# A change to a kernel

A Trainium2 kernel in Tile. Each change is traced through the code before it is run; then its result is given, and at the end why.

## The inputs

From the reference program:

~~~python
D_MODEL = 1024
BATCH = 1
SEQ = 256
DEPTH = 1
LA_HEADS = 4
LA_DK = 128
LA_DV = 128
LA_QK = LA_HEADS * LA_DK
LA_V = LA_HEADS * LA_DV
CONV_K = 4
CHUNK = 64
DIFF_HEADS = 4
DIFF_DH = 64
DIFF_DV = 2 * DIFF_DH
DIFF_QK = DIFF_HEADS * 2 * DIFF_DH
DIFF_V = DIFF_HEADS * DIFF_DV
Q_BLOCK = 128
NUM_BUCKETS = 32
MAX_DISTANCE = 128
D_MIX = LA_V + DIFF_V
SPLIT_SIZES = [3 * LA_QK if False else 2 * LA_QK + LA_V, LA_V, LA_HEADS, LA_HEADS, DIFF_QK, DIFF_QK, DIFF_V]
SPLIT_IDX = [int(s) for s in np.cumsum(SPLIT_SIZES)[:-1]]
IN_DIM = int(sum(SPLIT_SIZES))
LA_CONV_DIM = 2 * LA_QK + LA_V
D_FF = -(-(8 * D_MODEL // 3) // 256) * 256
NORM_EPS = 1e-6
GLA_HEADS = 4
GLA_DK = 64
GLA_DV = 128
GLA_LOWRANK = 16
GLA_TAU = 16.0
GLA_CHUNK = 64
MOBA_HEADS = 8
MOBA_DH = 64
MOBA_BLOCK = 256
MOBA_TOPK = 3
MOBA_QCHUNK = 128
REL_BUCKETS = 32
REL_MAX_DIST = 128
MEM_LEN = 256
MEM_HEADS = 4
MEM_DH = 128
N_GROUPS = 4
EXPERTS_PER_GROUP = 8
N_EXPERTS = N_GROUPS * EXPERTS_PER_GROUP
def setup_inputs(seed=0):
    out = dict(first_inputs(seed))
    for name, value in second_inputs(seed + 1).items():
        if name != "x":
            out[name + "_2"] = value
    return out
def setup_inputs(seed=0):
    import zlib
    import numpy as np
    out = dict(_drawn_inputs(seed))
    spreads = {}
    factors = {'lambda_q2': 2.771,
     'lambda_k2': 6.929,
     'g_mem_2': 7.671,
     'g_mix_2': 2.674,
     'g_gla_head_2': 3.499,
     'g_cross_2': 6.492,
     'b_router_group_2': 21.424,
     'b_router_expert_2': 57.512,
     'g_final_2': 8.049,
     'g_moe_2': 8.0}
    for name, (base, spread) in spreads.items():
        noise = np.random.default_rng([zlib.crc32(name.encode()), seed]).standard_normal(out[name].shape)
        drawn = base * np.exp(spread * noise) if base else spread * noise
        out[name] = __import__('jax').numpy.asarray(drawn.astype(out[name].dtype))
    for name, factor in factors.items():
        out[name] = (out[name] * factor).astype(out[name].dtype)
    return out
~~~

## The kernel

This version passes the check below. Parts that the changes do not touch are left out, as marked.

~~~python
import math
from contextlib import ExitStack
import numpy as np
import concourse.bass as bass
import concourse.tile as tile
from concourse import mybir
import concourse._compat as _compat
def _quiet(msg, *args, **kwargs):
    pass
_compat.warn_once_per_call_stack = _quiet
_compat.log.warn_once_per_call_stack = _quiet
F32 = mybir.dt.float32
# ... lines 13 to 19 left out
T, D = 256, 1024
NEG = -1.0e30
DFF = 2816
NE, DE = 32, 512
# ... lines 24 to 46 left out
    q, d = s % 64, np.arange(64)[None, :]
    same = (s // 64) == (c // 64)
    P = Pack()
    P.add("ident", np.eye(128, dtype=f))
    P.add("iota", np.broadcast_to(1 + np.arange(CAP), (128, CAP)).astype(f))
    P.add("tri", ((s <= c) & same).astype(f))
    P.add("blk", same.astype(f))
    P.add("half", np.concatenate([s // 64 == j for j in range(2)], 1).astype(f))
    P.add("tri64", (q <= d).astype(f))
    P.add("negm64", np.where(q <= d, 0.0, NEG).astype(f))
    lv = []
    for l in range(6):
        b = 1 << l
        lv.append((d // (2 * b) == q // (2 * b)) & ((d // b) % 2 == 1) & ((q // b) % 2 == 0))
    P.add("lv", np.stack(lv, 1).astype(f))
    P.add("strict", (s < c).astype(f))
    P.add("rev8", np.broadcast_to(8 - np.arange(8), (128, 8)).astype(f))
    return P
def onehot_strip():
    bk = t5_buckets()
    oh = np.zeros((33, 384), np.float32)
    for n in range(384):
        rel = min(n - 127, 255)
        oh[bk[rel] if rel >= 0 else 32, n] = 1.0 if rel >= 0 else NEG
    return oh
def colmajor(v):
    v = np.asarray(v)
    return v.reshape(-1, 128).T
def pack_small(I):
    g = lambda n: np.asarray(I[n])
    P = Pack()
    P.add("attn_norm", colmajor(g("attn_norm_w")[0]))
    P.add("ffn_norm", colmajor(g("ffn_norm_w")[0]))
    P.add("g_mix", colmajor(g("g_mix_2")[0]))
    P.add("g_cross", colmajor(g("g_cross_2")[0]))
    P.add("g_moe", colmajor(g("g_moe_2")[0]))
    P.add("g_mem", colmajor(g("g_mem_2")))
    P.add("conv", g("conv_w")[0].reshape(4, 12, 128).transpose(2, 1, 0))
    P.add("la_norm", g("la_norm_w")[0].reshape(128, 1))
    P.add("diff_norm", g("diff_norm_w")[0].reshape(128, 1))
    P.add("gla_norm", g("g_gla_head_2")[0].T)
    P.add("lam_q", np.stack([g("lambda_q1")[0], g("lambda_q2")[0]], 1))
    P.add("lam_k", np.stack([g("lambda_k1")[0], g("lambda_k2")[0]], 1))
    P.add("a_log", np.broadcast_to(g("a_log")[0], (128, 4)))
    P.add("dt_bias", np.broadcast_to(g("dt_bias")[0], (128, 4)))
    ba = np.zeros((1024, 8), np.float32)
    ba[:] = g("w_in")[0][:, 2048:2056]
    P.add("w_ba", ba.reshape(8, 128, 8).transpose(1, 0, 2))
    P.add("w_alr", g("w_in_2")[0][:, 1536:1552].reshape(8, 128, 16).transpose(1, 0, 2))
    P.add("w_alpha", np.concatenate([g("w_alpha_up_2")[0], g("b_alpha_2")[0][None]], 0))
    rb = np.concatenate([g("rel_bias"), g("rel_bias_2")], 1)
    P.add("rel_bias", np.concatenate([rb, np.ones((1, 12), np.float32)], 0))
    wr = np.concatenate([g("w_router_group_2")[0], g("w_router_expert_2")[0]], 1)
    P.add("w_rt", wr.reshape(8, 128, 36).transpose(1, 0, 2))
    P.add("b_rt", np.broadcast_to(np.concatenate([g("b_router_group_2")[0], g("b_router_expert_2")[0]]), (128, 36)))
    P.add("final_norm", colmajor(g("final_norm_w")))
    return P
RD = D ** -0.5
MEM = ((0, 1), (2,), (3,))
ORDER = ("k", "q", "v", "z", "dq", "dk", "dv")
TABLE = {AF.Exp: 0, AF.Ln: 1, AF.Silu: 2, AF.Sigmoid: 3}
TICK = 3413.0
WARM = 0.0
NS1 = 178
NWARM = 18
NKEEP = 5
NAFT = 1
NC1 = 128 + CAP
# ... lines 115 to 123 stand in the diff
           ("vector", "gpsimd"): 155, ("scalar", "gpsimd"): 170, ("gpsimd", "gpsimd"): 95}
    def __init__(self):
        self.free = dict.fromkeys(("tensor", "vector", "scalar", "gpsimd", "sync"), 0.0)
        self.dma, self.step = 0.0, 0.0
        self.tick, self.full, self.cols, self.recent = 0, False, 0.0, []
        self.table = None
        self.wr, self.rd = {}, {}
    def cost(self, eng, op, out, ins):
        n = 1
        for s in out.shape[1:]:
            n *= s
        if eng == "tensor":
            if op == "transpose":
                return max(56, 0.85 * n)
            m = ins[0].shape[-1]
            if ins[0].dtype == F32R:
                return max(109, 0.4225 * n)
            if m == 64:
                return max(80, n) if ins[0].shape[0] == 64 else max(110, 0.95 * n)
            return max(110 if m < 64 else 214, 1.68 * n)
        if n == 1 or op == "tensor_reduce":
            n = 1
            for s in ins[0].shape[1:] if ins else ():
                n *= s
        if eng == "scalar":
            return 0.714 * n + 150
        if eng == "vector":
            return n / 0.96 + (130 if any(i.space == PSUM for i in ins) else 65)
        return 0.84 * n + 36 if op == "memset" else 2.1 * n + 150
    def clock(self, t, c, n):
        k = int((t + c) / TICK)
        if k > self.tick:
            self.full = k == self.tick + 1 and self.cols >= 3300
            self.tick, self.cols = k, 0.0
        self.cols += n
        self.recent = [(a, b) for a, b in self.recent if a > t - TICK] + [(t, n)]
        return c if self.full else 2 * c
    def warm(self):
        t = self.free["tensor"]
        return sum(b for a, b in self.recent if a > t - TICK) >= WARM
    def at(self, ap, eng):
        t, e = self.wr.get(ap.tensor.name, (0.0, eng))
        return t + self.LAT.get((e, eng), 60 if e != eng else 0)
    def note(self, eng, op, args, kw):
        isap = lambda v: hasattr(v, "tensor") and hasattr(v, "ap")
        out = args[0]
        ins = [a for a in (*args[1:], *kw.values()) if isap(a)]
        t = self.free[eng]
        if op == "activation" and args[2] in TABLE and TABLE[args[2]] != self.table:
            t += 1283
            self.table = TABLE[args[2]]
        if op == "dma_start" and eng == "sync":
            t = max(t, self.dma)
        outs = [out] + [o for o in (kw.get("accum_out"),) if o is not None]
        if op == "tensor_tensor_reduce":
            outs.append(ins.pop())
        for a in ins:
            t = max(t, self.at(a, eng))
            if a.space == PSUM:
                t = max([t] + [e + 130 for o, e in self.rd.get(a.tensor.name, {}).items() if o != eng])
        for o in outs:
            t = max([t] + [e + (100 if n != eng else 0) for n, e in self.rd.get(o.tensor.name, {}).items()])
        if op == "dma_start":
            n = out.nbytes() / 360.0
            if eng == "sync":
                self.dma = self.free[eng] = t + n
            else:
                self.free[eng] = t + 1000
# ... lines 192 to 222 left out
class Stream:
    def __init__(self, K, plan):
# ... lines 225 to 234 left out
        self.after = lambda: None
        self.raw = [K.raw.tile([128, 2048], F32, name=f"wr{i}") for i in range(RAW)]
        self.hl = [[K.hl.tile([128, 1024], F32R, name=f"w{c}{i}") for c in "hl"] for i in range(HLB)]
    def load(self, upto=RAW):
        while self.loaded < len(self.units) and self.loaded < self.freed + upto:
            src, k, n = self.units[self.loaded]
            w = self.raw[self.loaded % RAW].rearrange("p (k n) -> p k n", n=n)
            src = src.rearrange("(k p) n -> p k n", p=128)
            step = k if self.loaded else k // 2
            for i in range(0, k, step):
                self.K.nc.sync.dma_start(w[:, i:i + step], src[:, i:i + step])
            self.loaded += 1
            self.after()
    def split(self):
# ... lines 249 to 252 left out
        if last:
            self.freed += 1
            self.load()
# ... lines 256 to 272 left out
    def next(self, name):
# ... lines 274 to 278 left out
        _, _, _, kk, n, _ = self.pieces[i]
        hi, lo = (w.rearrange("p (k n) -> p k n", n=n) for w in self.hl[i % HLB])
        return hi, lo, kk
class Experts:
    def __init__(self, K, pool):
        self.K, self.slots, self.units, self.n, self.early = K, [], {}, 0, True
        gu = [[(2 * p + j, q) for q in range(4) for j in range(2)] for p in range(NE // 2)]
        dn = [[(2 * p + j, 4 + q) for q in range(2) for j in range(2)] for p in range(NE // 2)]
        last = dn[-2][:2] + dn[-1][:2] + dn[-2][2:] + dn[-1][2:]
        dn[-2:] = last[:0], last
        self.order = gu[0] + [u for p in range(NE // 2) for u in (gu[p + 1] if p + 1 < NE // 2 else []) + dn[p]]
        self.more(pool, range(NRE))
    def more(self, pool, order):
        new = [pool.tile([128, 2048], F32, name=f"wm{i}") for i in range(len(order))]
        self.slots += [new[i] for i in order]
    def fetch(self, slot, e, q, cut=False):
        nc, I = self.K.nc, self.K.I
        one = (lambda w: w[0, e]) if isinstance(e, int) else (lambda w: w[0, e, :, :].rearrange("o k n -> (o k) n"))
        kp = lambda a: a.rearrange("(k p) n -> p k n", p=128)
        if q < 4:
            w = slot.rearrange("p (k c n) -> p k c n", k=2, c=2)
            for c, name in enumerate(("w_exp_gate_2", "w_exp_up_2")):
                nc.sync.dma_start(w[:, :, c], kp(one(I[name])[q * 256:(q + 1) * 256, :]))
        else:
            w = slot.rearrange("p (k n) -> p k n", k=4)
            src = kp(one(I["w_exp_down_2"])[:, (q - 4) * 512:(q - 3) * 512])
            if cut:
                return w, src
            nc.sync.dma_start(w, src)
        return w
    def load(self, upto):
        upto = min(upto, len(self.slots)) if self.early else upto
        while self.n < min(upto, len(self.order) - 2):
            self.units[self.order[self.n]] = self.fetch(self.slot(self.n), *self.order[self.n])
            self.n += 1
        if self.n == len(self.order) - 2 and upto >= len(self.order):
            two = [self.fetch(self.slot(self.n + i), *self.order[self.n + i], True) for i in range(2)]
            for k in range(0, 4):
                for w, src in two:
                    self.K.nc.sync.dma_start(w[:, k:k + 1], src[:, k:k + 1])
            for i, (w, _) in enumerate(two):
                self.units[self.order[self.n + i]] = w
            self.n += 2
    def slot(self, i):
        return self.slots[i % len(self.slots)]
class Trans:
# ... lines 325 to 329 left out
    def make(self):
        if self.h is None:
            self.h, self.l = ([self.pool.tile([128, 2, T], F32R, name=self.name + c, tag="g") for _ in range(self.n // 2)]
# ... lines 333 to 336 left out
    def rbc(self, n=2):
        return self.rb[:, None, :].to_broadcast([128, n, T])
# ... lines 339 to 342 left out
class K:
# ... lines 344 to 383 left out
    def drive(self, chains, until=None):
        until = until or chains
        chains = list(chains)
        while not all(c.done for c in until):
            chains = [c for c in chains if not c.done]
            self.jobs = [c for c in self.jobs if not c.done]
            self.S.pump()
# ... lines 391 to 401 left out
    def take(self, n=1):
        while len(self.freeb) < n:
            yield (n,)
        b = [self.freeb.pop(0) for _ in range(n)]
# ... lines 406 to 413 left out
    def job_ws(self, name, x, nk, evac, *deps):
# ... lines 415 to 418 left out
        while k < nk:
            yield from x.need(k)
            yield self.S.when()
            hi, lo, kk = self.S.next(name)
# ... lines 423 to 438 left out
    def job_as(self, name, x, nk, evac, *deps):
# ... lines 440 to 443 left out
        while k < nk:
            yield from x.need(k)
            yield self.S.when()
            hi, lo, kk = self.S.next(name)
# ... lines 448 to 463 left out
    def job_out(self, name, x, ss, first, second, done):
# ... lines 465 to 468 left out
        for half in range(2):
# ... lines 470 to 472 left out
            for n in range(2):
                k = 4 * half
                while k < 4 * half + 4:
                    yield self.S.when()
                    hi, lo, kk = self.S.next(name)
# ... lines 478 to 520 left out
    def row_bc(self, v, name):
        w = [self.g1([128, 512], name) for _ in range(2)]
# ... lines 523 to 525 left out
    def g1(self, shape, name, dt=F32):
        return self.G1.tile(shape, dt, name=name, tag="g")
    def g2(self, shape, name, dt=F32):
        return self.G2.tile(shape, dt, name=name, tag="g")
    def sums(self):
        return self.sm.tile([128, 2, 2], F32, name="nss", tag="nss", bufs=8)
# ... lines 532 to 541 left out
    def inv_rms(self, ss, t=slice(0, 2)):
        r = self.sm.tile([128, 2], F32, name="nr", tag="nr", bufs=8)[:, t]
# ... lines 544 to 550 left out
    def norm_half(self, x, n, g, out, after):
        nc = self.nc
        yield after
# ... lines 554 to 568 left out
        for kk in range(2):
            self.nc.vector.scalar_tensor_tensor(out.lo(k + kk), b[:, kk], gk[kk], out.hi(k + kk).bitcast(F32),
                                                op0=ALU.mult, op1=ALU.subtract)
    def rms(self, ss, out, after):
        for d in after:
            yield d
        out.r = self.inv_rms(ss)
        yield out.r
    def spread(self, out, scale):
        yield scale
        b = yield from self.take()
        for t in range(2):
            self.mm(b[:, t * 128:(t + 1) * 128], out.r[:, t:t + 1].to_broadcast([128, 128]), self.ident, True, True)
        rb = self.g1([128, T], "rb")
        yield
        self.nc.scalar.activation(rb, b[:, :T], AF.Copy)
        self.give(b)
        out.rb = rb
    def log1pexp(self, out, x, t1, t2, t3):
        nc = self.nc
        nc.vector.scalar_tensor_tensor(t1, x, -1.0, x, op0=ALU.mult, op1=ALU.min)
        yield t1
        nc.scalar.activation(t2, t1, AF.Exp)
        yield t2
        nc.vector.tensor_scalar(t1, t2, 1.0, None, op0=ALU.add)
        nc.vector.scalar_tensor_tensor(t2, t1, 1.0, t2, op0=ALU.subtract, op1=ALU.subtract)
        yield t1
        nc.scalar.activation(out, t1, AF.Ln)
        nc.scalar.activation(t3, out, AF.Exp, scale=-1.0)
        yield t3
        nc.vector.tensor_tensor(t2, t2, t3, op=ALU.mult)
        nc.vector.tensor_tensor(out, out, t2, op=ALU.subtract)
    def plan(self):
        I = self.I
        w1, w2 = I["w_in"][0], I["w_in_2"][0]
        wo, wo2, wco = I["w_out"][0], I["w_out_2"][0], I["w_co_2"][0]
        wgu, wd = I["w_gate_up"][0], I["w_down"][0]
        wkv, pg, pm = I["w_ckv_2"][0], I["w_proj_gla_2"][0], I["w_proj_moba_2"][0]
        cols = lambda w, c0, nk=8: [(w[k * 128:(k + 4) * 128, c0:c0 + 512], 4, 512) for k in range(0, nk, 4)]
        rows = lambda w, k0, k1: [(w[k * 128:(k + 2) * 128, :], 2, 1024) for k in range(k0, k1, 2)]
        outp = lambda w: [(w[h * 512:h * 512 + 512, n * 512:(n + 1) * 512], 4, 512) for h in range(2) for n in range(2)]
        mem = lambda i: [("mem", [(wkv[:, j * 256:(j + 1) * 256], 8, 256)]) for j in MEM[i]]
        start = dict(k=512, q=0, v=1024, z=1536, dq=2056, dk=2568, dv=3080)
        p = [*((n, cols(w1, start[n])) for n in ORDER),
             *mem(0), ("o1", outp(wo)), *mem(1)]
        nf = DFF // 256
        down = lambda f: ("f", [(wd[f * 256:(f + 1) * 256, :], 2, 1024)])
        for f in range(nf):
            p.append(("f", [(wgu[:, c:c + 256], 8, 256) for c in (f * 256, DFF + f * 256)]))
            if f:
                p.append(down(f - 1))
        p += [down(nf - 1), *mem(2), ("gqk", cols(w2, 0)), ("gv", cols(w2, 512)), ("gr", cols(w2, 1024)),
              ("qm", cols(w2, 1552)), ("km", cols(w2, 2064)), ("vm", cols(w2, 2576))]
        for h in range(2):
            p += [("zg", cols(w2, 3088 + h * 512)), ("zm", cols(w2, 4112 + h * 512))]
        for h in range(2):
            p += [("pg", cols(pg, h * 512, 4)), ("pm", cols(pm, h * 512, 4))]
        wcq = I["w_cq_2"][0]
        p += [("o2", outp(wo2))] + [("cq", [(wcq[:, c:c + 256], 8, 256)]) for c in (0, 256)] + [("o3", rows(wco, 0, 4))]
        return p
    def build(self):
        tc = self.tc
        with ExitStack() as top:
            P = lambda name, bufs, **kw: top.enter_context(tc.tile_pool(name=name, bufs=bufs, **kw))
            self.c = P("cst", 1)
            psum = P("psum", 1, space=PSUM)
            self.dram = P("dram", 1, space=DRAM)
            self.sm = P("sm", 2)
            top.enter_context(tc.manual_schedule())
            self.banks = [psum.tile([128, 512], F32, name=f"bank{i}") for i in range(8)]
            self.freeb, self.turn = list(self.banks), 0
            self.early = P("early", 1)
            prj = ExitStack()
            Q = lambda name, bufs: prj.enter_context(tc.tile_pool(name=name, bufs=bufs, side="left"))
            self.c2 = Q("cst2", 1)
            self.G1 = Q("g1", NG1)
            self.XT = Q("xt", NXT)
            self.hl = Q("hl", 1)
            self.raw = Q("raw", 1)
            with tc.tile_pool(name="g2", bufs=NG2, side="right") as self.G2:
                self.begin()
                self.experts = Experts(self, self.early)
                self.block1_attn()
                self.experts.load(NRE)
                self.block1_ffn()
                out = self.mixer()
            self.rt = P("rt", 1, side="right", reuse_waits="tile")
            self.experts.more(P("rawt", 1, side="right", reuse_waits="tile"), range(NRT))
            self.S.after = lambda: self.experts.load(self.experts.n + NAFT)
            self.S.after()
            self.drive(self.norm_, [out])
            self.mem_attn()
            prj.close()
            A = P("moe", 1, side="left", reuse_waits="tile")
            A.tile([128, 2700 - 2676], F32, name="pad")
            raw = lambda i: 11 + (len(self.S.units) - i) % RAW
            hl = lambda i: 7 + (len(self.S.pieces) - i) % HLB
            self.experts.more(P("rawl", 1, side="left", reuse_waits="tile"),
                              [raw(3), raw(2), 6, 5, raw(1), hl(4), hl(3), 2, hl(2), 0, 4, hl(1), 1, 3])
            self.experts.early = False
            self.moe(A)
    def begin(self):
        nc, I = self.nc, self.I
        self.mhalf = self.c.tile([128, 8], F32, name="mhalf")
        nc.gpsimd.memset(self.mhalf, -0.5)
        self.ones = self.c2.tile([128, 128], F32, name="ones")
        nc.gpsimd.memset(self.ones, 1.0)
        self.x = x = [self.c.tile([128, D], F32, name=f"x{t}") for t in range(2)]
        for t, q in enumerate((nc.sync, nc.scalar)):
            q.dma_start(x[t], I["x"][0, t * 128:(t + 1) * 128, :])
        self.cst = [self.c.tile([128, NC1], F32, name="cst1"),
                    self.c2.tile([128, I["consts"].shape[1] - NC1], F32, name="cst2")]
        self.sml = [self.c2.tile([128, NS1], F32, name="sml1"),
                    self.c2.tile([128, I["small"].shape[1] - NS1], F32, name="sml2")]
        nc.sync.dma_start(self.cst[0], I["consts"][:, :NC1])
        nc.sync.dma_start(self.sml[0], I["small"][:, :NS1])
        self.junk = self.c2.tile([128, 512], F32, name="junk")
        self.cut = self.c2.tile([128, 256], F32, name="cut")
        self.S = Stream(self, self.plan())
        self.S.load(2)
        nc.sync.dma_start(self.sml[1], I["small"][:, NS1:])
        nc.sync.dma_start(self.cst[1], I["consts"][:, NC1:])
        self.S.load()
        self.ident = self.const("ident")
        for _ in range(NWARM):
            self.mm(self.banks[0][:, :128], self.ones, self.ones, True, True)
    def bias_strip(self, after):
        nc = self.nc
        oh = self.g2([33, 384], "oneh")
        nc.sync.dma_start(oh, self.I["onehot"])
        yield after
        b = yield from self.take()
        self.mm(b[:12, :384], self.small("rel_bias")[:33], oh, True, True)
        s = self.g2([12, 384], "bts")
        nc.scalar.activation(s, b[:12, :384], AF.Copy)
        self.give(b)
        self.btd = self.dram.tile([12, 384], F32, name="btd", tag="btd")
        nc.gpsimd.dma_start(self.btd, s)
    def load_bias(self, h0):
        dst = self.g2([128, 2, 256], "btab")
        a = self.btd[h0:h0 + 2, :]
        self.nc.gpsimd.dma_start(dst, bass.AP(tensor=a.tensor, offset=a.offset, ap=[[1, 128], [384, 2], [1, 256]]))
        return dst
    def scores(self, s, q, k):
        self.mm(s[:, 0:128], q[:, 0:128], k[:, 128:256], True, True)
        self.mm(s[:, 128:384], q[:, 128:256], k, True, True)
    def softmax(self, s, bias):
        nc = self.nc
        parts = ((0, 128), (128, 384))
        zs, nms = [], []
        for s_, b in zip(s, bias):
            nm = self.sm.tile([128, 2], F32, name="smm", tag="smm", bufs=8)
            z = self.g2([128, 384], "smz")
            for i, (c0, c1) in enumerate(parts):
                nc.vector.tensor_tensor_reduce(z[:, c0:c1], s_[:, c0:c1], b[:, :c1 - c0], -1.0, -NEG, ALU.add, ALU.min,
                                               nm[:, i:i + 1])
            zs.append(z)
            nms.append(nm)
        out = []
        for z, nm in zip(zs, nms):
            rs = self.sm.tile([128, 2], F32, name="sme", tag="sme", bufs=8)
            p = self.g2([128, 384], "smp")
            yield z
            for i, (c0, c1) in enumerate(parts):
                nc.scalar.activation(p[:, c0:c1][:, ::-1], z[:, c0:c1], AF.Exp, scale=-1.0, bias=nm[:, i:i + 1],
                                     accum_out=rs[:, i:i + 1])
            out.append((p, rs))
        return out
    def probs_T(self, p):
        nc = self.nc
        b = yield from self.take()
        for i in range(3):
            nc.tensor.transpose(b[:, i * 128:(i + 1) * 128], p[:, i * 128:(i + 1) * 128], self.ident)
        pT = self.g2([128, 3, 128], "pT")
        yield
        nc.scalar.activation(pT, b[:, :384].rearrange("p (i n) -> p i n", i=3), AF.Copy)
        self.give(b)
        return pT
    def inv_norm(self, o, n, eps, rq=None, rq2=None):
        nc = self.nc
        ss = self.sm.tile([128, 4], F32, name="hss", tag="hss", bufs=4)
        f = self.sm.tile([128, 4], F32, name="hf", tag="hf", bufs=4)
        yield
        for h in range(n):
            nc.scalar.activation(self.junk[:, :128], o[:, h], AF.Square, accum_out=ss[:, h:h + 1])
        yield ss
        if rq is not None:
            nc.vector.tensor_tensor(ss[:, :n], ss[:, :n], rq2, op=ALU.mult)
        self.rsqrt(f[:, :n], ss[:, :n], 1.0 / 128, eps)
        yield f
# ... lines 759 to 778 left out
    def conv_silu(self, raw, which):
# ... lines 780 to 782 left out
        for h in range(5):
            if h < 4:
                src = raw[h // 2][:, h % 2]
                cw = conv[:, which * 4 + h]
                y = ys[h] = self.cv.tile([128, T], F32, name="cy", tag="cy")
                nc.scalar.activation(y, src, AF.Copy, scale=cw[:, 3:4])
                for i in range(3):
                    d = 3 - i
                    nc.vector.scalar_tensor_tensor(y[:, d:], src[:, :T - d], cw[:, i:i + 1], y[:, d:],
# ... lines 792 to 801 left out
            sq = self.cv.tile([128, 2, 128], F32, name="lsq", tag="lsq", bufs=2)
# ... lines 803 to 813 left out
    def block1_attn(self):
        with self.tc.tile_pool(name="cv", bufs=2, side="right") as self.cv:
# ... lines 816 to 818 left out
    def block1_attn_(self):
# ... lines 820 to 825 left out
        pair = lambda n, f: [f([128, 2, T], n) for _ in range(2)]
        kr, qr, vr = pair("kr", self.g2), pair("qr", self.g2), pair("vr", self.g2)
        qd, kd = pair("dqk", self.g1), pair("dqk", self.g1)
        zs, vd = [[self.g1([128, 4, 128], n) for _ in range(2)] for n in ("zs", "vd")]
# ... lines 830 to 849 left out
        self.mk = [self.g1([128, 2, T], "mk") for _ in range(2)]
        self.mv = [self.g1([128, 4, 128], "mv") for _ in range(2)]
# ... lines 852 to 857 left out
    def marks(self):
        return [Chain(None) for _ in range(2)]
# ... lines 860 to 865 left out
    def job_half(self, j, *deps):
# ... lines 867 to 870 left out
        for k0 in range(0, 8, 4):
            yield self.S.when()
            hi, lo, kk = self.S.next("mem")
# ... lines 874 to 891 left out
    def mem_norm(self, after):
        nc = self.nc
        yield after
        m = [[self.g2([128, 512], "memx") for _ in range(2)] for _ in range(2)]
# ... lines 896 to 921 left out
    def delta(self, xT, kr, qr, vr, zs, jk, jq, jv, jz, cat):
        nc = self.nc
        V = nc.vector
        wba = self.cv.tile([128, 2, 64], F32R, name="wba", tag="wba", bufs=1)
# ... lines 926 to 929 left out
        for k in range(8):
            yield from xT.need(k)
            self.mm(b[:8, :T], wba[:, 0, k], xT.hi(k), k == 0, False)
            self.mm(b[:8, :T], wba[:, 0, k], xT.lo(k), False, False)
            self.mm(b[:8, :T], wba[:, 1, k], xT.hi(k), False, k == 7)
        baT = self.g2([8, T], "baT")
        V.tensor_tensor(baT, b[:8, :T], xT.rb[:8], op=ALU.mult)
# ... lines 937 to 939 left out
        st = self.cv.tile([128, 24, 8], F32, name="lastat", tag="lastat", bufs=1)
# ... lines 941 to 944 left out
        BETA, X1, E1, U1, LN, RU, GG, G, EG, EKD, RK2, RK, PP, AA, BB, RQ, RQ2, SSQ, SSK = range(19)
        yield
        nc.scalar.activation(S24(E1), bav[:, :, 0:4], AF.Exp, scale=-1.0)
        ea = self.cv.tile([128, 4], F32, name="ea", tag="ea", bufs=1)
# ... lines 949 to 957 left out
        trg = self.g2([128, 8, 64], "trg")
# ... lines 959 to 968 left out
        egl = self.cv.tile([128, 2, 2, 4], F32, name="egl", tag="egl", bufs=1)
        yield
        V.tensor_copy(S8(G), gp[:, 0:8])
        V.tensor_tensor(S8(EKD), gp[:, 8:16], S8(G), op=ALU.subtract)
        ET = self.g2([128, 8, 64], "ET")
        egq = [self.g2([128, 8, 64], "egq") for _ in RR]
        for j, R in enumerate(RR):
# ... lines 976 to 978 left out
            V.tensor_tensor(ET[R], bj[R], st[R, G, :, None].to_broadcast([64, 8, 64]), op=ALU.subtract)
# ... lines 980 to 982 left out
        nc.scalar.activation(S8(EG), S8(G), AF.Exp)
# ... lines 984 to 987 left out
        self.kq = kq = [self.g2([128, 2, 2, 128], "kq") for _ in range(4)]
        self.vT = [self.g2([128, 2, 2, 128], "vT") for _ in range(2)]
# ... lines 990 to 997 left out
        for t in range(2):
# ... lines 999 to 1003 left out
            k_ = self.g2([128, 4, 2, 64], "KE")
# ... lines 1005 to 1020 left out
        kb, kd, av = [None] * 2, [None] * 2, [None] * 2
        MM = [None] * 2
        def masked(l):
            mks = self.g2([128, 2, 4, 64], "mk")
# ... lines 1025 to 1029 left out
        for l in range(6):
            pts = []
            for t in range(2):
# ... lines 1033 to 1038 left out
                pt = self.g2([128, 4, 64], "ipt")
# ... lines 1040 to 1046 left out
            for t in range(2):
# ... lines 1048 to 1051 left out
                m2 = self.g2([128, 2, 4, 64], "im")
# ... lines 1053 to 1072 left out
            if l == 0:
                yield 0
                for t in range(2):
# ... lines 1076 to 1080 left out
                    kb[t], kd[t] = self.g2([128, 4, 128], "kb"), self.g2([128, 4, 128], "kd")
# ... lines 1082 to 1085 left out
            if l == 1:
                qs = [self.g2([128, 4, 2, 64], "qs") for _ in range(2)]
# ... lines 1088 to 1100 left out
        for t in range(2):
# ... lines 1102 to 1106 left out
            av[t] = self.g2([128, 4, 128], "av")
# ... lines 1108 to 1111 left out
        for t in range(2):
# ... lines 1113 to 1118 left out
            wT.append(self.g2([128, 4, 128], "wT"))
# ... lines 1120 to 1129 left out
            u.append(self.g2([128, 4, 128], "u"))
# ... lines 1131 to 1133 left out
        S = None
        for t in range(2):
            vn = self.g2([128, 4, 128], "vn")
            ob = yield from self.take()
            O = ob.rearrange("p (h n) -> p h n", h=4)
            for j in range(2):
                R = RR[j]
                if S is None:
                    vsrc = u[t]
                    yield u[t]
                else:
                    bank = yield from self.take()
                    W = bank.rearrange("p (h n) -> p h n", h=4)
                    for h in range(4):
                        self.mm(W[R, h], wT[t][:, h, R], S[:, h], True, True)
# ... lines 1149 to 1152 left out
                    for h in range(4):
                        self.mm(O[R, h], qs[j][:, h, t], S[:, h], h == 0, False)
                    yield vn
                if not (t == 1 and j == 1):
# ... lines 1157 to 1160 left out
                    S2 = self.g2([128, 4, 128], "S")
                    yield
                    if S is None:
                        V.tensor_copy(S2, SP)
                    else:
                        nc.gpsimd.tensor_tensor(S2, S, egl[:, j, t, :, None].to_broadcast([128, 4, 128]), op=ALU.mult)
                        V.tensor_tensor(S2, S2, SP, op=ALU.add)
                    self.give(bank)
                for h in range(4):
                    self.mm(O[R, h], KE[t][R, h, 1], vsrc[R, h], S is None and h == 0, True)
                S = S2
                yield S
# ... lines 1173 to 1175 left out
            y = self.g2([128, 4, 128], "lay")
# ... lines 1177 to 1186 left out
    def diff_consts(self):
        nc = self.nc
        V = nc.vector
        one = lambda n, w: self.sm.tile([128, w], F32, name=n, tag=n, bufs=1)
# ... lines 1191 to 1200 left out
    def diff_head(self, h, qd, kd, vd, jdk, jdv, cat, after):
# ... lines 1202 to 1209 left out
        for c in after:
# ... lines 1211 to 1219 left out
        c = self.sm.tile([128, 2, 2], F32, name="dc", tag="dc", bufs=3)
# ... lines 1221 to 1223 left out
        p = self.g2([128, 384], "dp")
# ... lines 1225 to 1238 left out
        y = self.g2([128, 2, 128], "dy")
# ... lines 1240 to 1246 left out
        b, hi = bank[:, :T], cat.hi(4 + h)
# ... lines 1248 to 1250 left out
    def block1_ffn(self):
# ... lines 1252 to 1257 left out
        g = self.sm.tile([128, 8], F32, name="gfm", tag="gfm", bufs=1)
# ... lines 1259 to 1261 left out
    def job_ffn(self, xT, ss, done):
# ... lines 1263 to 1265 left out
        def gate_up(f):
# ... lines 1267 to 1269 left out
            for gi in range(2):
                for k0 in range(0, 8, 4):
                    yield from xT.need(k0)
                    yield self.S.when()
                    hi, lo, kk = self.S.next("f")
# ... lines 1275 to 1285 left out
            ht = Trans(self, self.G2, 2, "fh")
            for c in range(2):
                w = self.g2([128, 2, T], "fgu")
                nc.vector.tensor_tensor(w, gu[c].rearrange("p (i n) -> p i n", i=2), xT.rbc(), op=ALU.mult)
                nc.scalar.activation(w[:, 0], w[:, 0], AF.Silu)
                nc.vector.tensor_tensor(w[:, 1], w[:, 1], w[:, 0], op=ALU.mult)
                self.split(w[:, 1], ht.hi(c), ht.lo(c))
            return ht
        def down(f, ht):
            w = []
            if not acc:
                b = yield from self.take(4)
                acc[:] = b[:2], b[2:]
            for c in range(2):
                yield self.S.when()
                w.append(self.S.next("f"))
            for n in range(2):
                ns = slice(n * 512, (n + 1) * 512)
                for t in range(2):
                    for c in range(2):
                        self.rows(acc[n][t], ht, c, t, w[c][0][:, 0, ns], w[c][1][:, 0, ns],
                                  f == 0 and c == 0, f == nf - 1 and c == 1)
                        yield 0
                    if f == nf - 1:
                        self.residual(acc[n][t], t, n, ss)
                if f == nf - 1:
                    self.give(*acc[n])
                    self.finish(done[n])
        prev = None
        for f in range(nf):
            ht = yield from gate_up(f)
            if prev is not None:
                yield from down(f - 1, prev)
            prev = ht
        for b in gub:
            self.give(*b)
        yield from down(nf - 1, prev)
    def final_norm(self, ss, out, done):
        nc, I = self.nc, self.I
        V = nc.vector
        gb = self.row_bc(I["final_norm_w"], "gb")
        for d in done:
            yield d
        r = self.inv_rms(ss)
        yield r
        for h in out.half:
            yield h
        ss2 = self.sums()
        for n in range(2):
            for t in range(2):
                xs = self.x[t][:, n * 512:(n + 1) * 512]
                V.scalar_tensor_tensor(xs, xs, r[:, t:t + 1], gb[n], op0=ALU.mult, op1=ALU.mult)
                nc.scalar.activation(self.junk, xs, AF.Square, scale=RD, accum_out=ss2[:, t, n:n + 1])
            yield 0
        r2 = self.inv_rms(ss2)
        yield r2
        V.tensor_tensor(r2, r2, r, op=ALU.mult)
        out.r = r2
        yield r2
    def mixer(self):
        nc, I = self.nc, self.I
        xT, n2 = self.xT, self.norm_
        V = nc.vector
        G = lambda n, shp=(4, 128): self.g2([128] + list(shp), n)
        F = lambda ap: ap.rearrange("p a b -> p (a b)")
        qk, vg, rg, vm = [[G(n) for _ in range(2)] for n in ("gqk", "vg", "rg", "vm")]
        qm, km = [[G("qkm", (2, T)) for _ in range(2)] for _ in range(2)]
        jqk = self.job(self.job_ws("gqk", xT, 8, lambda i, b: V.tensor_tensor(
            qk[i].rearrange("p (c a) n -> p c (a n)", c=2), b, xT.rbc(), op=ALU.mult)))
        jgv = self.job(self.job_as("gv", xT, 8, self.to_sb(xT, vg)))
        jgr = self.job(self.job_as("gr", xT, 8, lambda t, b: nc.scalar.activation(
            F(rg[t]), b, AF.Silu, scale=xT.r[:, t:t + 1])))
        jqm = self.job(self.job_ws("qm", xT, 8, self.to_sb(xT, qm, 0.125)))
        jkm = self.job(self.job_ws("km", xT, 8, self.to_sb(xT, [x[:, :, ::-1] for x in km])))
        jvm = self.job(self.job_as("vm", xT, 8, self.to_sb(xT, vm)))
        sg = [G("msg", (2, T)) for _ in range(8)]
        jz = []
        for z, n in enumerate(("zg", "zm", "zg", "zm")):
            def sigm(i, b, z=z):
                V.tensor_tensor(sg[2 * z + i], b, xT.rbc(), op=ALU.mult)
                nc.scalar.activation(sg[2 * z + i], sg[2 * z + i], AF.Sigmoid)
            jz.append(self.job(self.job_ws(n, xT, 8, sigm)))
        og, om = Trans(self, self.G2, 4, "og"), Trans(self, self.G2, 4, "om")
        gla = Chain(self.gla(xT, qk, vg, rg, jqk, jgv, jgr, og))
        pairs = []
        for b in range(4):
            pairs.append(Chain(self.moba_pair(b, qm, km, vm, jkm, jvm, om, pairs[b - 2:b - 1])))
        mg = Trans(self, self.G1, 8, "mg")
        halves = []
        for half in range(2):
            def gated(i, b, half=half):
                s_ = sg[half * 4 + i]
                V.tensor_tensor(s_, b, s_, op=ALU.mult)
            def merged(i, b, half=half):
                s0, s1 = sg[half * 4 + i], sg[half * 4 + 2 + i]
                V.tensor_tensor(s1, b, s1, op=ALU.mult)
                V.tensor_tensor(s1, s0, s1, op=ALU.add)
                self.split(s1, mg.h[half * 2 + i], mg.l[half * 2 + i])
            self.job(self.job_ws("pg", og, 4, gated, gla))
            halves.append(self.job(self.job_ws("pm", om, 4, merged, *pairs)))
        self.ss = self.sums()
        done = self.marks()
        jo = self.job(self.job_out("o2", mg, self.ss, halves[:1], halves[1:], done))
        self.drive([*n2, gla, *pairs], halves)
        self.next_norm("g_cross", done)
        return jo
    def gla(self, xT, qk, vg, rg, jqk, jgv, jgr, og):
        nc = self.nc
        V = nc.vector
        RR = [slice(0, 64), slice(64, 128)]
        G = lambda n, shp=(4, 128): self.g2([128] + list(shp), n)
        F = lambda ap: ap.rearrange("p a b -> p (a b)")
        wa = self.g2([128, 2, 128], "walr", F32R)
        self.split(self.small("w_alr"), wa[:, 0], wa[:, 1])
        wa = wa.rearrange("p s (k n) -> p s k n", n=16)
        alr = self.g2([32, T], "alr")
        nc.gpsimd.memset(alr, 1.0)
        yield xT.half[1]
        yield xT.scale[0]
        b = yield from self.take()
        for k in range(8):
            self.mm(b[:16, :T], wa[:, 0, k], xT.hi(k), k == 0, False)
            self.mm(b[:16, :T], wa[:, 0, k], xT.lo(k), False, False)
            self.mm(b[:16, :T], wa[:, 1, k], xT.hi(k), False, k == 7)
        yield
        V.tensor_tensor(alr[:16], b[:16, :T], xT.rb[:16], op=ALU.mult)
        yield
        for t in range(2):
            self.mm(b[:, t * 256:(t + 1) * 256], alr[:17, t * 128:(t + 1) * 128], self.small("w_alpha")[:17], True, True)
        z, la, t1, t2, t3 = (G(n, (512,)) for n in ("gz", "gla", "gt1", "gt2", "gt3"))
        yield
        V.tensor_copy(z, b)
        self.give(b)
        yield from self.log1pexp(la, z, t1, t2, t3)
        V.scalar_tensor_tensor(la, z, 0.0, la, op0=ALU.min, op1=ALU.subtract)
        V.tensor_scalar(la, la, 1.0 / 16.0, None, op0=ALU.mult)
        z = t1 = t2 = t3 = None
        yield
        bp = yield from self.take()
        for blk in range(2):
            for t in range(2):
                self.mm(bp[:, (blk * 2 + t) * 128:(blk * 2 + t + 1) * 128],
                        la[:, t * 256 + blk * 128:t * 256 + (blk + 1) * 128], self.const("tri"), True, True)
        sh = (8, 64)
        bt, d1, d2 = G("gb", sh), G("gd1", sh), G("gd2", sh)
        yield
        V.tensor_copy(F(bt), bp)
# ... lines 1433 to 1436 left out
        e1, e2, e3, e4 = G("ge1", sh), G("ge2", sh), G("ge3", sh), G("ge4", sh)
# ... lines 1438 to 1443 left out
        qs, ki, qe, kd = G("gqs"), G("gki"), G("gqe"), G("gkd")
# ... lines 1445 to 1451 left out
        for par in range(2):
# ... lines 1453 to 1457 left out
            a_ = G("gam")
# ... lines 1459 to 1467 left out
        kdn = G("gkdn")
# ... lines 1469 to 1475 left out
        for n in range(3):
# ... lines 1477 to 1483 left out
            s_ = [G("gS", (2, 128)) for _ in range(2)]
# ... lines 1485 to 1500 left out
        for t in range(2):
# ... lines 1502 to 1515 left out
            y = G("gy")
# ... lines 1517 to 1524 left out
    def moba_pair(self, blk, qm, km, vm, jkm, jvm, om, after):
# ... lines 1526 to 1530 left out
        else:
            yield after[0]
# ... lines 1533 to 1542 left out
        for p, rs in e:
            yield rs
            c = self.sm.tile([128, 2], F32, name="mc", tag="mc", bufs=6)
# ... lines 1546 to 1563 left out
        self.split(bank[:, :T], om.hi(blk), om.lo(blk))
        self.give(bank)
    def mem_attn(self):
        nc = self.nc
        xT, n3 = self.xT, self.norm_
        q = [self.g1([128, 2, T], "cq") for _ in range(2)]
# ... lines 1570 to 1581 left out
    def job_cq(self, x, q):
        b = yield from self.take()
        for k0 in range(0, 8, 4):
            yield from x.need(k0)
            yield self.S.when()
            hi, lo, kk = self.S.next("cq")
# ... lines 1588 to 1600 left out
    def job_o3(self, co, heads, ss, done):
        taken = yield from self.take(4)
        ps = [taken[:2], taken[2:]]
        for k in (0, 1, (2, 3)):
            ks = k if isinstance(k, tuple) else (k,)
            w = []
            for k in ks:
                yield heads[k]
                yield self.S.when()
                w.append(self.S.next("o3"))
            for n in range(2):
                for t in range(2):
                    for (hi, lo, _), k in zip(w, ks):
# ... lines 1614 to 1620 left out
    def router(self, done, ss):
# ... lines 1622 to 1627 left out
        hT = [self.g1([128, 2, T], "hT") for _ in range(4)]
# ... lines 1629 to 1652 left out
        for _ in range(NKEEP):
# ... lines 1654 to 1746 left out
    def carve(self):
        free = [[0, self.junk], [0, self.cut]]
        def cut(w):
# ... lines 1750 to 1756 left out
        return cut
# ... lines 1758 to 1766 left out
    def mem_head(self, h, q, jq, co, after):
# ... lines 1768 to 1771 left out
        for c in after:
# ... lines 1773 to 1778 left out
        nm = self.sm.tile([128, 2], F32, name="cnm", tag="cnm", bufs=3)
        rs = self.sm.tile([128, 2], F32, name="crs", tag="crs", bufs=3)
        V.tensor_reduce(nm, b, axis=AX.X, op=ALU.max, negate=True)
        V.tensor_scalar(nm, nm, sc, None, op0=ALU.mult)
        p = self.g1([128, 2, T], "cp")
# ... lines 1784 to 1797 left out
        pT = self.g1([128, 2, T], "cpT")
# ... lines 1799 to 1801 left out
        for m in range(2):
            self.mm(bank[:, :T], self.mv[m][:, h], pT[:, m], m == 0, m == 1)
        yield
        self.split(bank[:, :T], co.hi(h), co.lo(h))
        self.give(bank)
    def moe(self, A):
        tc, nc, I = self.tc, self.nc, self.I
        V = nc.vector
        X = self.experts
        NR = len(X.slots)
        X.load(NR)
# ... lines 1813 to 1815 left out
        g8 = A.tile([8, 128], F32, name="g8")
# ... lines 1817 to 1827 left out
        def weights_T(n, pw, pwT=None):
# ... lines 1829 to 1831 left out
            if pwT is None:
                pwT = self.rt.tile([128, T], F32, name="pwT", tag="pwT")
            V.tensor_copy(pwT[:n * CAP], b[:n * CAP, :T])
            return pwT
        def gate_up(n, xe, ws):
            g = [self.bank() for _ in range(2)]
# ... lines 1838 to 1841 left out
            sg = A.tile([128, DE], F32, name="sg", tag="sg")
            R = slice(0, n * CAP)
            nc.scalar.activation(sg[R], g[0][R], AF.Silu)
            V.tensor_tensor(sg[R], g[1][R], sg[R], op=ALU.mult)
            return sg
        def hid_T(n, hd, hdT=None):
# ... lines 1848 to 1851 left out
            if hdT is None:
                hdT = A.tile([128, 4, 2 * CAP], F32, name="hdT", tag="hdT")
            nc.scalar.activation(hdT[:, :, R], b[:, :, R], AF.Copy)
            return hdT
        def down(n, hdT, ws, c, between=None, ys=None):
# ... lines 1857 to 1863 left out
            if ys is None:
                ys = A.tile([128, 512], F32, name="ys", tag="ys")
# ... lines 1866 to 1884 left out
        def square(c, t):
            junk = A.tile([128, 512], F32, name="junk", tag="sg")
# ... lines 1887 to 1903 left out
        def tokens(p, oh):
            return gather(2, oh, A.tile([128, 8, 2, CAP], F32, name="xe", tag="xe"))
# ... lines 1906 to 1908 left out
        X.load(8 + NR)
        most = nc.values_load(self.most[0:1, 0:1], min_val=0, max_val=T)
        ys = pwT = None
        for p in range(NP - 1):
# ... lines 1913 to 1920 left out
            X.load(12 * p + 16 + NR)
# ... lines 1922 to 1925 left out
            if p + 2 < NP:
                ys = down(2, hdT, unit(p), 0)
                X.load(12 * p + 18 + NR)
                ys = down(2, hdT, unit(p), 1, lambda: combine(p, 0, ys, pwT))
                X.load(12 * p + 20 + NR)
# ... lines 1931 to 1934 left out
        pwb = weights_T(2, oh, more[:, 512:512 + T])
# ... lines 1936 to 1941 left out
        with tc.If(most > CAP):
            with tc.For_i(0, NE, 1) as e:
                one = bass.ds(e, 1)
                rke = A.tile([128, 2, 2], F32, name="rke")
# ... lines 1946 to 1949 left out
                for _ in range(1, T // CAP):
# ... lines 1951 to 1967 left out
def host_arrays(inputs):
    arrays = {n: np.ascontiguousarray(np.asarray(inputs[n])) for n in _BIG}
    C, S = pack_consts(), pack_small(inputs)
    arrays["consts"], arrays["small"], arrays["onehot"] = C.array(), S.array(), onehot_strip()
    return arrays, C.off, S.off
def kernel(**inputs):
# ... lines 1974 to 1979 left out
    out = nc.dram_tensor("out_0_dram", (1, T, D), F32, kind="ExternalOutput").ap()
# ... lines 1981 to 1984 left out
~~~

## The check

Each version is built for the chip and then run in the instruction-level simulator with its race detector on. The run must end, and the outputs must be finite and agree with the reference within bounds. A version can fail by a data race, a semaphore race, a deadlock, NaN or inf, wrong values, a read of memory that it has not written, or a refusal by the build. The simulator fills memory that was never written with NaN and refuses most reads of bytes that still belong to an earlier tile. Tile gives a tile its slot at its first write; tiles of one tag take their slots in the order in which the code first writes them, while other ready work may be reordered; a deadlock over slots is found when the kernel is built.

## Change 1, to the kernel above

~~~diff
--- before.py
+++ after.py
@@ -115,9 +115,9 @@
 RAW = 3
 HLB = 4
 NXT = 8
-NG1 = 20
-NG2 = 22
-NRL, NRT, NRE = 14, 6, 3
+NG1 = 18
+NG2 = 20
+NRL, NRT, NRE = 14, 6, 4
 class Pace:
     LAT = {("tensor", "vector"): 200, ("tensor", "scalar"): 200, ("vector", "tensor"): 205, ("scalar", "tensor"): 225,
            ("gpsimd", "tensor"): 300, ("scalar", "vector"): 142, ("vector", "scalar"): 128, ("vector", "vector"): 127,
~~~

### Trace

1. The diff, one hunk, three edits.
- `NG1` 20 to 18: slots of pool `g1` (left side), tag `"g"`, used by `g1()` and by the `Trans` `mg`.
- `NG2` 22 to 20: slots of pool `g2` (right side), tag `"g"`, used by `g2()` and by `og`, `om`, `fh`.
- `NRE` 3 to 4: one more `[128, 2048]` F32 tile in pool `early`, and one more entry in `Experts.slots`; `X.load` bounds and `slot(i)` follow. No bank, semaphore or shape is edited.

2. Space. A `"g"` slot is sized to the largest tile, `[128, 512]` F32, 2048 bytes per partition. Four slots fewer free 8192 bytes. The new expert tile takes 2048 × 4 = 8192 bytes. While `g1` and `g2` are both open, the net is zero.

3. After `g2` closes, `rt` and `rawt` open while `g1` is still open: growth 8192, saving 4096, net 4096 more. After `prj.close()` neither saving applies, so the expert phase holds 8192 more. Expert slots go from 3+6+14 = 23 (188416 bytes) to 24 (196608). Add `x` 2 × 4096 = 8192, `sg` 2048, `ys` 2048, `pwT` 1024, `g8` 512, `pad` 96: 210528. The Trainium skill, SBUF, gives about 208 KiB usable, so about 2,300 bytes remain.

4. Do the other tiles fit in about 2,300? `cst1` takes (128+CAP) × 4, `hdT` 32·CAP, `xe` 64·CAP: 512 + 100·CAP. `R = slice(0, n * CAP)` with n = 2 bounds CAP at 64; its value is left out. At CAP = 16 that is 2112, leaving about 200 for pool `sm` and the routing tiles; at 32 it is 3712, too much. A refusal for space is plausible, but the total cannot be closed from the printed lines.

5. Expert ring. `raw(i)` is 11 to 13, `hl(i)` 7 to 10; the list names 0 to 13 once each, 14 tiles, matching `NRL`. With `early` true, `upto = min(upto, len(self.slots))` stops loads at 4, then 10, so no slot is overwritten. In `moe`, unit i goes to slot i % 24. `X.load(8 + NR)` reaches unit 31, reusing slots 0 to 7, the eight gate/up units of pair 0. The bounds scale with `NR`, so the distance between write and last reader is preserved. The order holds 16 × 12 = 192 units; `min(upto, len(self.order) - 2)` caps the end. The ring itself is sound.

6. `g2` in `mixer`: how many slots are held at the peak of `gla`? `job_ws("gqk")` writes `qk[0..1]`; `gv`, `gr` write `vg`, `rg`: 6 slots. `qm`, `km` add 4, `vm` 2: 12, held until the `moba_pair` chains have read them. In `gla`, `wa`, `alr`, `z`, `t1`, `t2`, `la`, `t3` make 7; after `log1pexp` only `la` survives. Then `bt, d1, d2` and `e1..e4` make up to 7, and `qs, ki, qe, kd` follow, reading `qk`. GLA's own peak comes later, with `kdn`, `qe`, `e3`, two `gam` and six `gS` tiles: about 11.

7. Concurrent users. `softmax` takes, per head, one `smz` and one `smp`, then `probs_T` a `pT`; `load_bias` holds one `btab`. `pairs[b - 2:b - 1]` is empty for b = 0 and b = 1, so two pairs run together, each up to 1 + 2 + 2 slots. `sg` adds 8 as `zg`, `zm` finish, read only by `pg` and `pm`, which wait for `gla` and all pairs; `og`, `om` add 4 each, written at the ends of those chains. 12 + 8 + 10 exceeds 22 if all coincide, so the passing count rests on the emission order that `drive` and `Pace` produce.

8. Can a short pool form a cycle? First writes of tag `"g"` follow code order. Take `V.tensor_tensor(sg[2 * z + i], b, ...)` needing slot 21: it waits for a release, yet the readers that release earlier tiles (`gla`, `softmax`) write new `"g"` tiles later in that order. If every holder's last read has to wait for that write, the build finds a slot cycle. The same applies in `delta`: `kr, qr, vr` 6, `kq` 4, `vT` 2, `trg`, `ET`, `egq` 2, `KE` 2, then `mk`, `ipt`, `im`, `kb`, `kd`, `qs`, beside `diff_head` and `memx` 4. The release points are left out.

9. `g1` in block 1: `dqk` 4, `zs`/`vd` 4, `mk`/`mv` 4, `rb`; in `mem_attn`: `mk`/`mv` 4, `cq` 2, `hT` 4, `cp`/`cpT` per head, `rb`. Printed counts stay near 18 at most, with unprinted `Trans` pools possibly adding.

10. Weighing. Data races are unlikely: Tile orders slot reuse, and step 5 closes the ring. Two build-time faults compete. The `g2` demand of steps 7 and 8 sits around the old 22, and a cut to 20 likely blocks slot assignment during scheduling; the space excess of step 4 is possible but unproven. The forecast is a deadlock over slots found at build, with a space refusal second.

Verdict before the run: it deadlocks (chance of passing: 15 in 100).

### Result

The version was refused by the build.

~~~text
ValueError: Not enough space for pool "rawt" with 48 kb per partition, max_allocated=0 in MemoryType.SB. There was 44 kb per partition left
  Pool allocated at kernel.py:632
  line 1982, in kernel: K(tc, nc, aps, out, coff, soff).build()
  line 631, in build: with ExitStack() as top:
~~~

## Why change 1 failed

Another version passed the same check. Against the failing version (the hunks that bear on the fault; 3 others are left out):

~~~diff
--- before.py
+++ after.py
@@ -115,9 +115,10 @@
 RAW = 3
 HLB = 4
 NXT = 8
-NG1 = 18
-NG2 = 20
-NRL, NRT, NRE = 14, 6, 4
+NG1 = 20
+NG2A = 22
+NG2 = 17
+NRL, NRT, NRE = 14, 4, 5
 class Pace:
     LAT = {("tensor", "vector"): 200, ("tensor", "scalar"): 200, ("vector", "tensor"): 205, ("scalar", "tensor"): 225,
            ("gpsimd", "tensor"): 300, ("scalar", "vector"): 142, ("vector", "scalar"): 128, ("vector", "vector"): 127,
@@ -637,7 +638,6 @@
             top.enter_context(tc.manual_schedule())
             self.banks = [psum.tile([128, 512], F32, name=f"bank{i}") for i in range(8)]
             self.freeb, self.turn = list(self.banks), 0
-            self.early = P("early", 1)
             prj = ExitStack()
             Q = lambda name, bufs: prj.enter_context(tc.tile_pool(name=name, bufs=bufs, side="left"))
             self.c2 = Q("cst2", 1)
@@ -645,11 +645,12 @@
             self.XT = Q("xt", NXT)
             self.hl = Q("hl", 1)
             self.raw = Q("raw", 1)
-            with tc.tile_pool(name="g2", bufs=NG2, side="right") as self.G2:
+            with tc.tile_pool(name="g2a", bufs=NG2A, side="right") as self.G2:
                 self.begin()
-                self.experts = Experts(self, self.early)
                 self.block1_attn()
-                self.experts.load(NRE)
+            self.experts = Experts(self, P("early", 1, side="right", reuse_waits="tile"))
+            with tc.tile_pool(name="g2", bufs=NG2, side="right", reuse_waits="tile") as self.G2:
+                self.S.after = lambda: self.experts.load(min(self.experts.n + NAFT, NRE))
                 self.block1_ffn()
                 out = self.mixer()
             self.rt = P("rt", 1, side="right", reuse_waits="tile")
~~~

The rule comes from the message: a pool must fit in the SBUF left when it is allocated.

`self.experts.more(P("rawt", 1, side="right", reuse_waits="tile"), range(NRT))` asks for 6 tiles of `[128, 2048]` F32, which is 6 × 8 = 48 KiB per partition. By then the `with` block of `g2` has closed, so the cut in `NG2` buys nothing there. `early` and `g1` are both still open. `NRE` 3 to 4 adds 8 KiB to `early`, and `NG1` 20 to 18 returns 4 KiB.

The same `rawt` line fitted in the passing kernel because `early`, `g1` and `rawt` took 24 + 40 + 48 = 112 KiB. Now they need 32 + 36 + 48 = 116 KiB. The message reports 44 left, exactly 4 short, so the old layout had no slack at the message's precision.

The repair is a real cure. With `NRL, NRT, NRE = 14, 4, 5` and `NG1 = 20` the three pools take 40 + 40 + 32 = 112 KiB again. `early` is now opened only after `g2a` closes, beside a `g2` of 17 slots, so its five tiles do not coexist with the 22-slot pool.

On a chip. The build refuses this version, so no program exists and nothing reaches a chip.

The trace in hindsight. Step 3 found the excess, "growth 8192, saving 4096, net 4096 more", and moved on without adding up that phase.

The printed lines allowed the sum in bytes: `x` 8192, `early` 32768, `g1` 36864, `xt` likely 8 × 2048 = 16384, `hl` 32768, `raw` 24576, `ones`, `junk`, `cut` 3584, `rawt` 49152, `pwT` 1024, `cst2` 3624, `sml1` plus `sml2` 3624, `cst1` over 512. With `xt` at that size, the sum is at least 213072, above the roughly 212992 usable by the Trainium skill, SBUF, before pool `sm`.

Step 10 then ranked a slot deadlock first, although step 8 admitted "The release points are left out". That ranking was wrong: the build stopped on space for `rawt`, so the result does not show whether the deadlock exists. The passing version keeps `NG2A = 22` for `block1_attn` and runs `block1_ffn` and `mixer` with `NG2 = 17` in a different layout. This does not settle step 10's estimate that the `g2` demand of `mixer` sits around 22. Steps 4 and 10 placed the space risk in the expert phase, but the refusal came earlier, at `rawt`. The overflow suspected in step 4 is not the one reported and stays untested, since the passing version holds 5 + 4 + 14 = 23 slots, as the original kernel did.

To carry over. When a change shrinks some pools to pay for a larger one, add up SBUF at every point where a pool opens, counting only the pools still open there. A saving in a pool that has already closed pays for nothing.
